# Reordering the SBUF allocations: large tensors moved to a 2 KiB boundary, the phase A scratch area permuted, and the per-pass parameter tables moved behind the hidden buffer

A Trainium2 kernel in raw Bass, reviewed for correctness before it was run.

## The reference

~~~python
import jax, jax.numpy as jnp
from jax import lax
import numpy as np
D_MODEL = 1024
BATCH = 1
SEQ = 512
DEPTH = 1
N_MEM = 256
POOL_WIDTH = D_MODEL
POOL_WINDOWS = (2, 4, 8, 16)
POOL_GROUPS = len(POOL_WINDOWS)
POOL_GROUP_DIM = POOL_WIDTH // POOL_GROUPS
LRU_WIDTH = D_MODEL
LRU_HEADS = 8
LRU_HEAD_DIM = LRU_WIDTH // LRU_HEADS
LRU_CONV = 4
LRU_C = 8.0
SCONV_WIDTH = D_MODEL
SCONV_K = 3
N_BRANCH = 3
SPLIT_POINTS = (POOL_WIDTH,
                POOL_WIDTH + LRU_WIDTH,
                POOL_WIDTH + LRU_WIDTH + SCONV_WIDTH,
                POOL_WIDTH + LRU_WIDTH + 2 * SCONV_WIDTH,
                POOL_WIDTH + LRU_WIDTH + 3 * SCONV_WIDTH)
IN_COLS = POOL_WIDTH + LRU_WIDTH + 3 * SCONV_WIDTH + N_BRANCH * D_MODEL
X_HEADS = 4
X_HEAD_DIM = D_MODEL // X_HEADS
D_FF = -(-8 * D_MODEL // (3 * 256)) * 256
ALPHA = (2 * DEPTH) ** 0.25
BETA = (8 * DEPTH) ** -0.25
LN_EPS = 1e-5
kernel_name = "hybrid_pool_rglru_shortconv_deepnorm"
def layer_norm(x, g, b):
    xf = x.astype(jnp.float32)
    mu = jnp.mean(xf, axis=-1, keepdims=True)
    var = jnp.mean(jnp.square(xf - mu), axis=-1, keepdims=True)
    y = (xf - mu) * lax.rsqrt(var + LN_EPS)
    return (y * g.astype(jnp.float32) + b.astype(jnp.float32)).astype(x.dtype)
def causal_depthwise_conv(u, w):
    k, c = w.shape
    return lax.conv_general_dilated(
        u, w[:, None, :].astype(u.dtype), window_strides=(1,),
        padding=((k - 1, 0),), dimension_numbers=("NWC", "WIO", "NWC"),
        feature_group_count=c)
def multiscale_pool(u, pool_w, pool_scale):
    bsz, s, _ = u.shape
    uf = u.astype(jnp.float32)
    cs = jnp.cumsum(uf, axis=1)
    count = jnp.arange(1, s + 1, dtype=jnp.float32)[None, :, None]
    outs = []
    for g, win in enumerate(POOL_WINDOWS):
        sl = slice(g * POOL_GROUP_DIM, (g + 1) * POOL_GROUP_DIM)
        c = cs[..., sl]
        lag = jnp.pad(c, ((0, 0), (win, 0), (0, 0)))[:, :s]
        outs.append((c - lag) / jnp.minimum(count, float(win)) - uf[..., sl])
    p = jnp.stack(outs, axis=2).astype(u.dtype)
    y = jnp.einsum("bsgc,gcd->bsgd", p, pool_w).reshape(bsz, s, POOL_WIDTH)
    return y * pool_scale
def rg_lru(u, conv_w, conv_b, w_r, b_r, w_i, b_i, lam):
    v = causal_depthwise_conv(u, conv_w) + conv_b
    bsz, s, _ = v.shape
    vh = v.reshape(bsz, s, LRU_HEADS, LRU_HEAD_DIM)
    r = jax.nn.sigmoid(jnp.einsum("bshc,hcd->bshd", vh, w_r).reshape(bsz, s, LRU_WIDTH) + b_r)
    i = jax.nn.sigmoid(jnp.einsum("bshc,hcd->bshd", vh, w_i).reshape(bsz, s, LRU_WIDTH) + b_i)
    log_a = -LRU_C * r.astype(jnp.float32) * jax.nn.softplus(-lam.astype(jnp.float32))
    a = jnp.exp(log_a)
    bterm = jnp.sqrt(-jnp.expm1(2.0 * log_a)) * (i * v).astype(jnp.float32)
    def combine(left, right):
        a1, b1 = left
        a2, b2 = right
        return a1 * a2, a2 * b1 + b2
    _, h = lax.associative_scan(combine, (a, bterm), axis=1)
    return h.astype(u.dtype)
def gated_short_conv(b_gate, c_gate, h, conv_w, w_out):
    return (b_gate * causal_depthwise_conv(c_gate * h, conv_w)) @ w_out
def hybrid_mixer(x, w_in, b_in, pool_w, pool_scale, lru_conv_w, lru_conv_b,
                 lru_w_r, lru_b_r, lru_w_i, lru_b_i, lru_lambda, lru_w_out,
                 sconv_w, sconv_w_out, w_mix_out):
    bsz, s, _ = x.shape
    z = x @ w_in + b_in
    z_pool, z_lru, z_b, z_c, z_h, z_gate = jnp.split(z, SPLIT_POINTS, axis=-1)
    y_pool = multiscale_pool(z_pool, pool_w, pool_scale)
    y_lru = rg_lru(z_lru, lru_conv_w, lru_conv_b, lru_w_r, lru_b_r,
                   lru_w_i, lru_b_i, lru_lambda) @ lru_w_out
    y_conv = gated_short_conv(z_b, z_c, z_h, sconv_w, sconv_w_out)
    gates = jax.nn.sigmoid(z_gate).reshape(bsz, s, N_BRANCH, D_MODEL)
    merged = (gates[:, :, 0] * y_pool + gates[:, :, 1] * y_lru
              + gates[:, :, 2] * y_conv)
    return merged @ w_mix_out
def memory_cross_attention(x, mem, w_q, w_k, w_v, w_o):
    bsz, s, _ = x.shape
    m = mem.shape[1]
    q = (x @ w_q).reshape(bsz, s, X_HEADS, X_HEAD_DIM)
    k = (mem @ w_k).reshape(bsz, m, X_HEADS, X_HEAD_DIM)
    v = (mem @ w_v).reshape(bsz, m, X_HEADS, X_HEAD_DIM)
    scores = jnp.einsum("bshd,bmhd->bhsm", q, k).astype(jnp.float32) * (X_HEAD_DIM ** -0.5)
    p = jax.nn.softmax(scores, axis=-1).astype(x.dtype)
    o = jnp.einsum("bhsm,bmhd->bshd", p, v).reshape(bsz, s, D_MODEL)
    return o @ w_o
def swiglu(x, w_gate, w_up, w_down):
    return (jax.nn.silu(x @ w_gate) * (x @ w_up)) @ w_down
def setup_inputs(seed: int = 0) -> dict:
    key = jax.random.key(seed)
    ks = jax.random.split(key, 28)
    def nrm(k, shape, scale):
        return jax.random.normal(k, shape, jnp.float32) * scale
    a0 = jax.random.uniform(ks[12], (DEPTH, LRU_WIDTH), jnp.float32, 0.9, 0.999)
    sig = a0 ** (1.0 / LRU_C)
    lru_lambda = jnp.log(sig) - jnp.log1p(-sig)
    return {
        "x": nrm(ks[0], (BATCH, SEQ, D_MODEL), 1.0),
        "mem": nrm(ks[1], (BATCH, N_MEM, D_MODEL), 1.0),
        "w_in": nrm(ks[2], (DEPTH, D_MODEL, IN_COLS), D_MODEL ** -0.5),
        "b_in": nrm(ks[3], (DEPTH, IN_COLS), 0.02),
        "pool_w": nrm(ks[4], (DEPTH, POOL_GROUPS, POOL_GROUP_DIM, POOL_GROUP_DIM), POOL_GROUP_DIM ** -0.5),
        "pool_scale": 1.0 + nrm(ks[5], (DEPTH, POOL_WIDTH), 0.1),
        "lru_conv_w": nrm(ks[6], (DEPTH, LRU_CONV, LRU_WIDTH), LRU_CONV ** -0.5),
        "lru_conv_b": nrm(ks[7], (DEPTH, LRU_WIDTH), 0.02),
        "lru_w_r": nrm(ks[8], (DEPTH, LRU_HEADS, LRU_HEAD_DIM, LRU_HEAD_DIM), LRU_HEAD_DIM ** -0.5),
        "lru_b_r": nrm(ks[9], (DEPTH, LRU_WIDTH), 0.02),
        "lru_w_i": nrm(ks[10], (DEPTH, LRU_HEADS, LRU_HEAD_DIM, LRU_HEAD_DIM), LRU_HEAD_DIM ** -0.5),
        "lru_b_i": nrm(ks[11], (DEPTH, LRU_WIDTH), 0.02),
        "lru_lambda": lru_lambda,
        "lru_w_out": nrm(ks[13], (DEPTH, LRU_WIDTH, D_MODEL), LRU_WIDTH ** -0.5),
        "sconv_w": nrm(ks[14], (DEPTH, SCONV_K, SCONV_WIDTH), SCONV_K ** -0.5),
        "sconv_w_out": nrm(ks[15], (DEPTH, SCONV_WIDTH, D_MODEL), SCONV_WIDTH ** -0.5),
        "w_mix_out": nrm(ks[16], (DEPTH, D_MODEL, D_MODEL), BETA * D_MODEL ** -0.5),
        "xa_w_q": nrm(ks[17], (DEPTH, D_MODEL, D_MODEL), D_MODEL ** -0.5),
        "xa_w_k": nrm(ks[18], (DEPTH, D_MODEL, D_MODEL), D_MODEL ** -0.5),
        "xa_w_v": nrm(ks[19], (DEPTH, D_MODEL, D_MODEL), BETA * D_MODEL ** -0.5),
        "xa_w_o": nrm(ks[20], (DEPTH, D_MODEL, D_MODEL), BETA * D_MODEL ** -0.5),
        "ffn_w_gate": nrm(ks[21], (DEPTH, D_MODEL, D_FF), D_MODEL ** -0.5),
        "ffn_w_up": nrm(ks[22], (DEPTH, D_MODEL, D_FF), D_MODEL ** -0.5),
        "ffn_w_down": nrm(ks[23], (DEPTH, D_FF, D_MODEL), BETA * D_FF ** -0.5),
        "ln_g": 1.0 + nrm(ks[24], (DEPTH, 3, D_MODEL), 0.05),
        "ln_b": nrm(ks[25], (DEPTH, 3, D_MODEL), 0.02),
    }
def reference(x, mem, w_in, b_in, pool_w, pool_scale, lru_conv_w, lru_conv_b,
              lru_w_r, lru_b_r, lru_w_i, lru_b_i, lru_lambda, lru_w_out,
              sconv_w, sconv_w_out, w_mix_out, xa_w_q, xa_w_k, xa_w_v, xa_w_o,
              ffn_w_gate, ffn_w_up, ffn_w_down, ln_g, ln_b):
    for l in range(DEPTH):
        mix = hybrid_mixer(x, w_in[l], b_in[l], pool_w[l], pool_scale[l],
                           lru_conv_w[l], lru_conv_b[l], lru_w_r[l], lru_b_r[l],
                           lru_w_i[l], lru_b_i[l], lru_lambda[l], lru_w_out[l],
                           sconv_w[l], sconv_w_out[l], w_mix_out[l])
        x = layer_norm(ALPHA * x + mix, ln_g[l, 0], ln_b[l, 0])
        xa = memory_cross_attention(x, mem, xa_w_q[l], xa_w_k[l], xa_w_v[l], xa_w_o[l])
        x = layer_norm(ALPHA * x + xa, ln_g[l, 1], ln_b[l, 1])
        ff = swiglu(x, ffn_w_gate[l], ffn_w_up[l], ffn_w_down[l])
        x = layer_norm(ALPHA * x + ff, ln_g[l, 2], ln_b[l, 2])
    return x
_drawn_inputs = setup_inputs
def setup_inputs(seed=0):
    import zlib
    import numpy as np
    out = dict(_drawn_inputs(seed))
    spreads = {}
    factors = {'lru_b_r': 64.0, 'lru_b_i': 50.336}
    for name, (base, spread) in spreads.items():
        noise = np.random.default_rng([zlib.crc32(name.encode()), seed]).standard_normal(out[name].shape)
        drawn = base * np.exp(spread * noise) if base else spread * noise
        out[name] = __import__('jax').numpy.asarray(drawn.astype(out[name].dtype))
    for name, factor in factors.items():
        out[name] = (out[name] * factor).astype(out[name].dtype)
    return out
~~~

## The kernel before

This version passed the check below.

Parts that the change does not touch are left out, as marked.

~~~python
from contextlib import ExitStack
import concourse.bass as bass
from concourse import mybir
ALU = mybir.AluOpType
ACT = mybir.ActivationFunctionType
AX = mybir.AxisListType
F32 = mybir.dt.float32
F32R = mybir.dt.float32r
P = 128
SPLIT_SLOTS = 4
RAW_SLOTS = 2
LOOKAHEAD = SPLIT_SLOTS - 1
LN_EPS = 1e-5
POOL_WINDOWS = (2, 4, 8, 16)
POOL_PAD = max(POOL_WINDOWS)
LRU_TAPS = 4
SCONV_TAPS = 3
TINY = 2.0 ** -100
(B_POOL, B_LRU, B_B, B_C, B_H, B_GATE0, B_GATE1, B_GATE2, POOL_SCALE, LRU_W0, LRU_W1, LRU_W2, LRU_W3,
 LRU_B, RATE_R_B, RATE_I_B, LAMBDA, SC_W0, SC_W1, SC_W2, DECAY, DECAY_EXP) = range(22)
class Signal:
    def __init__(self, sem, credit=0):
        self.sem, self.credit = sem, credit
    def done(self, n):
        return n + (1 + self.credit)
def hybrid_layer(nc, x, mem, w_in, b_in, pool_w, pool_scale, lru_conv_w, lru_conv_b, lru_w_r, lru_b_r,
                 lru_w_i, lru_b_i, lru_lambda, lru_w_out, sconv_w, sconv_w_out, w_mix_out, xa_w_q,
                 xa_w_k, xa_w_v, xa_w_o, ffn_w_gate, ffn_w_up, ffn_w_down, ln_g, ln_b, out):
    _, SEQ, D = x.shape
    M = mem.shape[1]
    FF = ffn_w_gate.shape[2]
    DEPTH = w_in.shape[0]
    ALPHA = (2 * DEPTH) ** 0.25
    KT = D // P
    TT = SEQ // P
    MT = M // P
    HT = FF // P
    HEADS = 4
    HD = D // HEADS
    SCORE_SCALE = float(HD) ** -0.5
    GROUPS = len(POOL_WINDOWS)
    COLS = 2048 // KT
    HALF = D // 2
    assert DEPTH == 1 and SEQ == 512 and COLS == 256 and HD == 256 and D == 1024
    A_BODY, B_BODY, F_BODY, G_BODY = 12, 20, 4, 4
    A_ITERS, B_ITERS, F_ITERS = GROUPS, KT // 4, HT // 2
    HEAD_STEPS = 6
    A0 = 0
    B0 = A0 + A_BODY * A_ITERS
    C0 = B0 + B_BODY * B_ITERS
    D0 = C0 + KT
    E0 = D0 + HEAD_STEPS * HEADS
    F0 = E0 + KT
    G0 = F0 + F_BODY * F_ITERS
    G_ITERS = (HT - 6) // G_BODY
    G_TAIL = HT - G_ITERS * G_BODY
    STEPS = G0 + HT
    POOL_STEPS = (0, 1, 2, 3)
    S_UNIT = 3
    with ExitStack() as ctx:
        def sb(name, shape, dt=F32, where=ctx):
            return where.enter_context(nc.sbuf_tensor(name, shape, dt))
        def signal(name, credit=0):
            return Signal(ctx.enter_context(nc.semaphore(name)), credit)
        ident = sb("ident", [P, P])
        par = sb("par", [P, DECAY_EXP + 1, KT])
        corr = sb("corr", [P, GROUPS, POOL_PAD])
        inv_win = sb("inv_win", [P, GROUPS])
        xT_h = sb("xT_h", [P, KT, SEQ], F32R)
        xT_l = sb("xT_l", [P, KT, SEQ], F32R)
        raw = sb("raw", [P, RAW_SLOTS, 2048])
        wh = sb("wh", [P, SPLIT_SLOTS, 1024], F32R)
        wl = sb("wl", [P, SPLIT_SLOTS, 1024], F32R)
        act32 = sb("act32", [P, KT, SEQ])
        cur = sb("cur", [P, DECAY_EXP + 1, 2])
        cur_b = sb("cur_b", [P, 3, 4])
        soft = sb("soft", [P, 8, KT])
        sums = sb("sums", [P, TT, 2])
        neg_mean = sb("neg_mean", [P, TT])
        squares = sb("squares", [P, TT])
        dev = sb("dev", [P, TT])
        eps = sb("eps", [P, 1])
        rstd = sb("rstd", [P, TT])
        row_max = sb("row_max", [P, TT])
        neg_max = sb("neg_max", [P, TT])
        row_sum = sb("row_sum", [P, TT])
        inv_sum = sb("inv_sum", [P, TT])
        with ExitStack() as scope:
            lru_h = sb("lru_h", [P, KT, SEQ], F32R, scope)
            lru_l = sb("lru_l", [P, KT, SEQ], F32R, scope)
            cnv_h = sb("cnv_h", [P, KT, SEQ], F32R, scope)
            cnv_l = sb("cnv_l", [P, KT, SEQ], F32R, scope)
        with ExitStack() as scope:
            sb("lru_first", [P, KT - 2, SEQ], F32, scope)
            u1 = sb("u1", [P, POOL_PAD + SEQ], F32, scope)
            sb("to_cnv_h", [P, (2 * KT + KT - 2) * SEQ - (KT - 2) * SEQ - (POOL_PAD + SEQ)], F32, scope)
            ra1 = sb("ra1", [P, 2, SEQ], F32, scope)
            sb("cnv_first", [P, KT - 2, SEQ], F32, scope)
            si1 = sb("si1", [P, 2, SEQ], F32, scope)
        st_h = sb("st_h", [P, SPLIT_SLOTS, SEQ], F32R)
        st_l = sb("st_l", [P, SPLIT_SLOTS, SEQ], F32R)
        gb = sb("gb", [P, 2, D])
        xnat = sb("xnat", [P, TT, D])
        kT_h = sb("kT_h", [P, 2, M], F32R)
        kT_l = sb("kT_l", [P, 2, M], F32R)
        v_h = sb("v_h", [P, 2, MT, HD], F32R)
        v_l = sb("v_l", [P, 2, MT, HD], F32R)
        qT_h = sb("qT_h", [P, 2, SEQ], F32R)
        qT_l = sb("qT_l", [P, 2, SEQ], F32R)
        probs = sb("probs", [P, TT, M])
        silu = probs[:].rearrange("p t m -> p (t m)").rearrange("p (l s) -> p l s", l=2)
        scaled = probs[:].rearrange("p t m -> p (t m)")
        with ExitStack() as scope:
            u = (sb("u", [P, POOL_PAD + SEQ], F32, scope)[:], u1[:])
            ws = (sb("ws", [P, SEQ], F32, scope)[:], act32[:, KT - 1, :])
            p_h = sb("p_h", [P, 2, SEQ], F32R, scope)
            p_l = sb("p_l", [P, 2, SEQ], F32R, scope)
            zl = sb("zl", [P, LRU_TAPS - 1 + SEQ], F32, scope)
            v = sb("v", [P, 2, SEQ], F32, scope)
            vr_h = sb("vr_h", [P, 2, SEQ], F32R, scope)
            vr_l = sb("vr_l", [P, 2, SEQ], F32R, scope)
            c = sb("c", [P, 2, SEQ], F32, scope)
            ch = sb("ch", [P, SCONV_TAPS - 1 + SEQ], F32, scope)
            o = sb("o", [P, 2, SEQ], F32, scope)
            rt = (sb("rt", [P, SEQ], F32, scope)[:], ra1[:, 0, :])
            ae = (sb("ae", [P, SEQ], F32, scope)[:], ra1[:, 1, :])
            sq = (sb("sq", [P, SEQ], F32, scope)[:], si1[:, 0, :])
            ig = (sb("ig", [P, SEQ], F32, scope)[:], si1[:, 1, :])
        with ExitStack() as scope:
            gates = sb("gates", [P, 3, 2, SEQ], F32, scope)
            memT_h = sb("memT_h", [P, KT, M], F32R, scope)
            memT_l = sb("memT_l", [P, KT, M], F32R, scope)
            mem_nat = sb("mem_nat", [P, MT, D], F32, scope)
            pT_h = sb("pT_h", [P, MT, SEQ], F32R, scope)
            pT_l = sb("pT_l", [P, MT, SEQ], F32R, scope)
        with ExitStack() as scope:
            rows = sb("rows", [P, 2, P], F32, scope)
            tok1 = sb("tok1", [P, POOL_PAD], F32, scope)
        hidden = sb("hidden", [P, HT, SEQ])
        ps = ctx.enter_context(nc.psum_tensor("ps", [P, 8, 512], F32))
        x_in = [ctx.enter_context(nc.semaphore(f"x_in{t}")) for t in range(TT)]
        rows_in = ctx.enter_context(nc.semaphore("rows_in"))
        rows_in_act = ctx.enter_context(nc.semaphore("rows_in_act"))
        first_in = ctx.enter_context(nc.semaphore("first_in"))
        raw_in = [ctx.enter_context(nc.semaphore(f"raw_in{n}")) for n in range(RAW_SLOTS)]
        small_in = ctx.enter_context(nc.semaphore("small_in"))
        mem_in = ctx.enter_context(nc.semaphore("mem_in"))
        res_in = ctx.enter_context(nc.semaphore("res_in"))
        gb_in = ctx.enter_context(nc.semaphore("gb_in"))
        stored = ctx.enter_context(nc.semaphore("stored"))
        consts = signal("consts")
        ident_set = signal("ident_set")
        iv_done = signal("iv_done", 2)
        weights_used = signal("weights_used", SPLIT_SLOTS)
        par_full = signal("par_full")
        xt_full = signal("xt_full")
        tok_full = signal("tok_full")
        scores_full = signal("scores_full")
        q_first = signal("q_first")
        pT_full = signal("pT_full")
        pv_full = signal("pv_full")
        w_hi = signal("w_hi")
        xt_hi = signal("xt_hi")
        soft_exp = signal("soft_exp")
        zl_full = signal("zl_full")
        v_tap0 = signal("v_tap0")
        vr_hi = signal("vr_hi")
        u_full = signal("u_full")
        p_hi = signal("p_hi", 2)
        c_full = signal("c_full")
        r_full = signal("r_full")
        i_full = signal("i_full", 2)
        t_full = signal("t_full")
        e_full = signal("e_full")
        sq_full = signal("sq_full")
        o_tap0 = signal("o_tap0")
        gate_full = signal("gate_full", 3)
        st_hi = signal("st_hi")
        squares_done = signal("squares_done")
        dev_full = signal("dev_full")
        kT_hi = signal("kT_hi")
        v_hi = signal("v_hi")
        q_hi = signal("q_hi")
        exp_done = signal("exp_done")
        pT_hi = signal("pT_hi")
        silu_full = signal("silu_full", 1)
        w_lo = signal("w_lo", SPLIT_SLOTS)
        xt_lo = signal("xt_lo")
        par_done = signal("par_done")
# ... lines 190 to 214 left out
        CONV, POOL, LRU, SCONV, OUT, LN = 3, 3, 8, 3, 3, 4
# ... lines 216 to 221 left out
        LOADS = {"A": (0, 0, 3, 2), "B": (12, 8, 5, 5), "C": (22, 18, 0, 0), "D": (24, 20, 0, 0),
                 "E": (30, 26, 0, 0), "F": (32, 28, 1, 1), "G": (43, 39, 1, 1)}
        FIRST = {"A": A0, "B": B0, "C": C0, "D": D0, "E": E0, "F": F0, "G": G0}
        BODY = {"A": A_BODY, "B": B_BODY, "C": 0, "D": 0, "E": 0, "F": F_BODY, "G": G_BODY}
# ... lines 226 to 236 left out
        def raw_part(phase, s):
            r, half = s // 2 % RAW_SLOTS, s % 2
            size = 512 if is_small(phase, s) else 1024
            return raw[:, r, half * size:(half + 1) * size], size
        def param_rows():
            def tiles(w):
# ... lines 243 to 253 left out
        def _(sp):
# ... lines 255 to 258 left out
            def slot(unit):
                return raw[:, unit % RAW_SLOTS, :]
            def col_slot(unit):
                return slot(unit).rearrange("p (k n) -> p k n", k=KT)
            def row_slot(unit):
                return slot(unit).rearrange("p (k n) -> p k n", k=2)
            for t in range(TT):
                sp.dma_start(act32[:].rearrange("p k s -> p (k s)")[:, t * D:(t + 1) * D],
                             x[0, t * P:(t + 1) * P, :]).then_inc(x_in[t], 16)
                if t == 1:
# ... lines 269 to 321 left out
        def _(pool):
# ... lines 323 to 330 left out
            def split(n):
                pool.wait_ge(w_hi.sem, w_hi.done(n))
                pool.wait_ge(w_lo.sem, w_lo.done(n - 1))
                src = raw[:, n // 2 % RAW_SLOTS, n % 2 * 1024:(n % 2 + 1) * 1024]
                nc.gpsimd.tensor_tensor(wl[:, n % SPLIT_SLOTS, :], src, wh[:, n % SPLIT_SLOTS, :].bitcast(F32),
                                        ALU.subtract).then_inc(w_lo.sem, 1)
            split(A0)
# ... lines 338 to 362 left out
        def _(pe):
# ... lines 364 to 369 left out
            def col_unit(phase, it, unit, bank, mh, ml, width=SEQ, first=None):
                for half in range(2):
                    s = 2 * unit + half
                    weights_ready(phase, it, s)
                    h_, l_ = (w[:, s % SPLIT_SLOTS, :].rearrange("p (k n) -> p k n", k=4) for w in (wh, wl))
                    for l in range(2):
                        for k in range(4):
# ... lines 377 to 391 left out
            pe.wait_ge(consts.sem, consts.done(0))
            x_nat0 = act32[:].rearrange("p k s -> p (k s)").rearrange("p (t d) -> p t d", t=TT)
            def keep_busy(n):
                for _ in range(n):
# ... lines 396 to 403 left out
            def half_tokens(phase, unit, bank, part, between):
                tokens = slice(part * SEQ // 2, (part + 1) * SEQ // 2)
                for half in range(2):
                    s = 2 * unit + half
                    if part == 0:
                        weights_ready(phase, 0, s)
                    h_, l_ = (w[:, s, :].rearrange("p (k n) -> p k n", k=4) for w in (wh, wl))
                    for l in range(2):
                        for k in range(4):
                            kk = 4 * half + k
                            last = mm3(ps[:, bank + l, tokens],
                                       h_[:, k, l * P:(l + 1) * P], l_[:, k, l * P:(l + 1) * P],
                                       xT_h[:, kk, tokens], xT_l[:, kk, tokens], kk == 0, kk == KT - 1)
                    if part == 1:
                        last.then_inc(weights_used.sem, 1)
                    if (part, s) in between:
                        between[(part, s)]()
            def a_pass(i, first=False):
# ... lines 422 to 432 left out
                else:
                    pe.wait_ge(i_full.sem, i_full.done(i * 2 - 2))
                    col_unit("A", i, 0, 0, xT_h, xT_l)
                pe.wait_ge(i_full.sem, i_full.done(i * 2 - 1))
                col_unit("A", i, 1, 2, xT_h, xT_l)
                pe.wait_ge(sconv_step.sem, sconv_step.done(i * (2 * SCONV) - SCONV))
                col_unit("A", i, 2, 4, xT_h, xT_l)
                weights_ready("A", i, 6)
                pe.wait_ge(p_lo.sem, p_lo.done(j1))
                pe.wait_ge(par_done.sem, par_done.done(0))
                pe.wait_ge(out_step.sem, out_step.done(i * (2 * OUT) - OUT))
                h_, l_ = (w[:, 2, 0:512].rearrange("p (k n) -> p k n", k=2) for w in (wh, wl))
                for l in range(2):
                    for k in range(2):
                        last = mm3(ps[:, 6 + l, :], h_[:, k, l * P:(l + 1) * P], l_[:, k, l * P:(l + 1) * P],
                                   p_h[:, k, :], p_l[:, k, :], k == 0, k == 1)
                last.then_inc(weights_used.sem, 1)
                weights_ready("A", i, 7)
                pe.wait_ge(vr_lo.sem, vr_lo.done(j1))
                pe.wait_ge(u_full.sem, u_full.done(j1))
                for l in range(2):
                    for g in range(2):
                        at = (2 * g + l) * P
                        last = mm3(ps[:, 2 * l + g, :], wh[:, 3, at:at + P], wl[:, 3, at:at + P],
                                   vr_h[:, l, :], vr_l[:, l, :], True, True)
                last.then_inc(weights_used.sem, 1)
                pe.wait_ge(c_full.sem, c_full.done(j1))
                col_unit("A", i, 4, 4, xT_h, xT_l)
                pe.wait_ge(ypool.sem, ypool.done(j1))
                col_unit("A", i, 5, 6, xT_h, xT_l)
            a_pass(0, first=True)
            with pe.Fori(1, A_ITERS) as i:
                a_pass(i)
            with pe.Fori(0, B_ITERS) as i:
                pe.wait_ge(i_full.sem, i_full.done(KT - 2))
                pe.wait_ge(merge_step.sem, merge_step.done(i * 20 + (merge_at(-1, 1, 1))))
                col_unit("B", i, 0, 0, xT_h, xT_l)
                pe.wait_ge(i_full.sem, i_full.done(KT - 1))
                pe.wait_ge(merge_step.sem, merge_step.done(i * 20 + (merge_at(-1, 3, 1))))
                col_unit("B", i, 1, 2, xT_h, xT_l)
                pe.wait_ge(sconv_step.sem, sconv_step.done(SCONV * (KT - 1)))
                pe.wait_ge(gate_full.sem, gate_full.done(i * 12 - 3))
                col_unit("B", i, 2, 4, xT_h, xT_l)
                pe.wait_ge(out_step.sem, out_step.done(OUT * KT - 1))
                pe.wait_ge(gate_full.sem, gate_full.done(i * 12 - 1))
# ... lines 478 to 481 left out
                pe.wait_ge(gate_full.sem, gate_full.done(i * 12 + 3))
                col_unit("B", i, 5, 2, xT_h, xT_l)
                pe.wait_ge(gate_full.sem, gate_full.done(i * 12 + 5))
                col_unit("B", i, 6, 4, xT_h, xT_l)
                pe.wait_ge(merge_step.sem, merge_step.done(i * 20 + merge_at(0, 1, 1)))
                col_unit("B", i, 7, 6, xT_h, xT_l)
                pe.wait_ge(merge_step.sem, merge_step.done(i * 20 + merge_at(0, 3, 1)))
                col_unit("B", i, 8, 0, lru_h, lru_l)
# ... lines 490 to 495 left out
            def accumulate_half(slot, bank, t, half, start, stop):
                return mm3(ps[:, bank + half, :],
                           st_h[:, slot, t * P:(t + 1) * P], st_l[:, slot, t * P:(t + 1) * P],
                           wh[:, slot, half * HALF:(half + 1) * HALF], wl[:, slot, half * HALF:(half + 1) * HALF],
                           start, stop)
            def accumulate(slot, bank, t, start, stop):
# ... lines 502 to 507 left out
            def k_outer(phase, it, s, stage, start):
                k_ready(phase, it, s, stage)
                for t in range(TT):
                    last = accumulate(s % SPLIT_SLOTS, 2 * t, t, start, False)
                last.then_inc(weights_used.sem, 1)
            def turn_next(phase, t):
# ... lines 514 to 517 left out
            def last_four(phase, s0, stage0, t, bank):
                if phase == "G" and t == TT - 1:
                    for half in range(2):
                        for n in range(4):
                            last = accumulate_half((s0 + n) % SPLIT_SLOTS, bank, t, half, False, n == 3)
                        if half == 0:
                            last.then_inc(tok_full.sem, 1)
                    last.then_inc(weights_used.sem, 1)
                    return
                for n in range(4):
                    if n == 2 and t >= 2 and phase != "G":
                        turn_next(phase, t - 2)
                    if t == 0:
                        k_ready(phase, 0, s0 + n, stage0 + n)
                    last = accumulate((s0 + n) % SPLIT_SLOTS, bank, t, False, n == 3)
                    if t == TT - 1:
                        last.then_inc(weights_used.sem, 1)
# ... lines 535 to 563 left out
            for h in range(HEADS):
# ... lines 565 to 577 left out
                for half in range(2):
# ... lines 579 to 581 left out
                    weights_ready("D", 0, s)
                    h_, l_ = (w[:, s % SPLIT_SLOTS, :].rearrange("p (k n) -> p k n", k=4) for w in (wh, wl))
                    for m in range(MT):
                        for k in range(4):
# ... lines 586 to 592 left out
                else:
                    turn_probs(h - 1)
                    pe.wait_ge(q_lo.sem, q_lo.done(2 * h - 1))
                col_unit("D", 0, 3 * h + 2, 4, xT_h, xT_l, first=q_first)
                if h:
                    pe.wait_ge(kT_lo.sem, kT_lo.done(2 * h + 1))
# ... lines 599 to 636 left out
            with pe.Fori(1, F_ITERS) as i:
                pe.wait_ge(silu_full.sem, silu_full.done(i * 2 - 1))
                col_unit("F", i, 0, 0, xT_h, xT_l)
                pe.wait_ge(h_full.sem, h_full.done(i * 2 - 1))
                col_unit("F", i, 1, 2, xT_h, xT_l)
            for k in range(G_BODY):
                k_ready("G", 0, k, 2 * KT + k)
# ... lines 644 to 658 left out
        def _(act):
            def split(phase, it, s):
                s += LOOKAHEAD
                act.wait_ge(weights_used.sem, weights_used.done(step_no(phase, it, s - SPLIT_SLOTS)))
                if is_small(phase, s):
                    act.wait_ge(small_in, 48 * (it + 1))
                elif s % 2 == 0:
                    wait_raw(act, phase, it, s // 2)
                src, size = raw_part(phase, s)
                nc.scalar.activation(wh[:, s % SPLIT_SLOTS, 0:size], src, ACT.Copy).then_inc(w_hi.sem, 1)
            def turned(first, t, bank, dst, width):
                for half in range(2):
# ... lines 671 to 677 left out
            def stage_c(k):
                stage(lambda: act.wait_ge(merge_step.sem, merge_step.done(merge_at(k // 2, 4, k % 2))),
                      act32[:, k, :], k, k % SPLIT_SLOTS)
            def stage_e(k):
                stage(lambda: act.wait_ge(ot_full.sem, ot_full.done(k)), act32[:, k, :], k, k % SPLIT_SLOTS)
            def deviation(n, t, bank):
                tile = n * TT + t
# ... lines 685 to 695 left out
            for t in range(TT):
                turned(2 * t, t, 2 * t, xT_h, P)
                if t == 0:
                    act.wait_ge(first_in, 16)
                    nc.scalar.activation(wh[:, 0, :], raw[:, 0, 0:1024], ACT.Copy).then_inc(w_hi.sem, 1)
                if t == 2:
                    wait_raw(act, "A", 0, 0)
                    nc.scalar.activation(wh[:, 1, :], raw[:, 0, 1024:2048], ACT.Copy).then_inc(w_hi.sem, 1)
            split("A", 0, -1)
            act.wait_ge(soft_step.sem, soft_step.done(1))
            nc.scalar.activation(soft[:, 2, :], soft[:, 1, :], ACT.Exp).then_inc(soft_exp.sem, 1)
            def gate_chains(i):
                act.wait_ge(weights_used.sem, weights_used.done(step_no("A", i, 7)))
                act.wait_ge(lru_step.sem, lru_step.done(i * (2 * LRU) - 1))
                for l in range(2):
                    nc.scalar.activation(rt[l], ps[:, 2 * l, :], ACT.Sigmoid,
                                         bias=cur[:, RATE_R_B, l:l + 1]).then_inc(r_full.sem, 1)
                    nc.scalar.activation(ig[l], ps[:, 2 * l + 1, :], ACT.Sigmoid,
                                         bias=cur[:, RATE_I_B, l:l + 1]).then_inc(i_full.sem, 1)
                for l in range(2):
                    act.wait_ge(r_full.sem, r_full.done(i * 2 + l))
                    nc.scalar.activation(ae[l], rt[l], ACT.Exp,
                                         scale=cur[:, DECAY_EXP, l:l + 1]).then_inc(e_full.sem, 1)
                for l in range(2):
                    act.wait_ge(e_full.sem, e_full.done(i * 2 + l))
                    nc.scalar.activation(rt[l], rt[l], ACT.Tanh,
                                         scale=cur[:, DECAY, l:l + 1]).then_inc(t_full.sem, 1)
                for l in range(2):
                    act.wait_ge(lru_step.sem, lru_step.done(i * (2 * LRU) + l))
                    nc.scalar.activation(sq[l], sq[l], ACT.Sqrt).then_inc(sq_full.sem, 1)
            split("A", 0, 0)
            with act.Fori(0, A_ITERS) as i:
                for s in range(A_BODY):
                    if s:
                        split("A", i, s)
                    if s in (2, 3):
# ... lines 732 to 737 left out
                        nc.scalar.activation(zl[:, LRU_TAPS - 1:], ps[:, l, :], ACT.Identity,
                                             bias=cur[:, B_LRU, l:l + 1]).then_inc(zl_full.sem, 1)
                        act.wait_ge(zl_full.sem, zl_full.done(j))
                        act.wait_ge(iv_done.sem, iv_done.done(j - 2))
                        nc.scalar.activation(v[:, l, :], zl[:, 0:SEQ], ACT.Identity,
                                             scale=cur[:, LRU_W0, l:l + 1],
                                             bias=cur[:, LRU_B, l:l + 1]).then_inc(v_tap0.sem, 1)
                    if s in (3, 4):
                        j = i * 2 + (s - 3)
                        act.wait_ge(conv_step.sem, conv_step.done(j * CONV + 2))
                        nc.scalar.activation(vr_h[:, s - 3, :], v[:, s - 3, :], ACT.Copy).then_inc(vr_hi.sem, 1)
                    if s == 4:
                        act.wait_ge(weights_used.sem, weights_used.done(step_no("A", i, 3)))
                        for l in range(2):
                            j = i * 2 + l
                            act.wait_ge(pool_step.sem, pool_step.done(j * POOL - 4))
                            nc.scalar.activation(u[l][:, POOL_PAD:], ps[:, 2 + l, :], ACT.Identity,
                                                 bias=cur[:, B_POOL, l:l + 1]).then_inc(u_full.sem, 1)
                        for l in range(2):
                            j = i * 2 + l
                            act.wait_ge(pool_step.sem, pool_step.done(j * POOL + 2))
                            nc.scalar.activation(p_h[:, l, :], ws[l], ACT.Copy).then_inc(p_hi.sem, 1)
                    if s in (6, 7):
                        l = s - 6
# ... lines 762 to 764 left out
                        nc.scalar.activation(c[:, l, :], ps[:, 4 + l, :], ACT.Identity,
                                             bias=cur[:, B_C, l:l + 1]).then_inc(c_full.sem, 1)
                    if s == 8:
                        gate_chains(i)
                    if s in (10, 11):
# ... lines 770 to 773 left out
                        nc.scalar.activation(o[:, l, :], ch[:, 0:SEQ], ACT.Identity,
                                             scale=cur[:, SC_W0, l:l + 1]).then_inc(o_tap0.sem, 1)
                split("A", i, A_BODY)
            def b_pass(i, last=False):
# ... lines 778 to 886 left out
            with act.Fori(0, G_ITERS) as i:
                for s in range(G_BODY):
                    split("G", i, s)
                    nc.scalar.activation(st_h[:, (s + LOOKAHEAD) % SPLIT_SLOTS, :],
                                         hidden[:, i * G_BODY + (s + LOOKAHEAD), :], ACT.Copy).then_inc(st_hi.sem, 1)
            for s in range(G_ITERS * G_BODY, HT - LOOKAHEAD):
                split("G", 0, s)
                nc.scalar.activation(st_h[:, (s + LOOKAHEAD) % SPLIT_SLOTS, :],
                                     hidden[:, s + LOOKAHEAD, :], ACT.Copy).then_inc(st_hi.sem, 1)
            for t in range(TT):
                deviation(2, t, 2 * t)
        @block.vector
        def _(dve):
            def split(phase, it, s):
                s += LOOKAHEAD
                dve.wait_ge(w_hi.sem, w_hi.done(step_no(phase, it, s)))
                src, size = raw_part(phase, s)
                slot = s % SPLIT_SLOTS
                nc.vector.tensor_tensor(wl[:, slot, 0:size], src, wh[:, slot, 0:size].bitcast(F32),
                                        ALU.subtract).then_inc(w_lo.sem, 1)
            def turned(first, t, bank, dst_h, dst):
# ... lines 908 to 961 left out
            for t in range(TT):
                turned(2 * t, t, 2 * t, xT_h, xT_l)
                if t == 2:
                    dve.wait_ge(w_lo.sem, w_lo.done(A0))
# ... lines 966 to 972 left out
            def soft_op(ins):
                ins.then_inc(soft_step.sem, 1)
                dve.wait_ge(soft_step.sem, soft_step.done(n_soft[0]))
                n_soft[0] += 1
            neg, z, den, f, f2, acc = (soft[:, n, :] for n in (0, 2, 3, 5, 6, 7))
            soft_op(nc.vector.tensor_scalar(neg, par[:, LAMBDA, :], -1.0, None, ALU.mult))
            soft_op(nc.vector.tensor_tensor(soft[:, 1, :], neg, par[:, LAMBDA, :], ALU.min))
            dve.wait_ge(soft_exp.sem, soft_exp.done(0))
            soft_op(nc.vector.tensor_scalar(den, z, 2.0, None, ALU.add))
            soft_op(nc.vector.reciprocal(soft[:, 4, :], den))
            soft_op(nc.vector.tensor_tensor(f, z, soft[:, 4, :], ALU.mult))
            soft_op(nc.vector.tensor_tensor(f2, f, f, ALU.mult))
            soft_op(nc.vector.tensor_scalar(acc, f2, 1.0 / 17, None, ALU.mult))
# ... lines 986 to 990 left out
            soft_op(nc.vector.scalar_tensor_tensor(out=par[:, DECAY, :], in0=acc, scalar=8.0, in1=neg,
                                                   op0=ALU.mult, op1=ALU.add))
            soft_op(nc.vector.tensor_scalar(par[:, DECAY_EXP, :], par[:, DECAY, :], -2.0, None, ALU.mult))
            for l in range(2):
                nc.vector.memset(u[l][:, 0:POOL_PAD], 0.0).then_inc(pads.sem, 1)
# ... lines 996 to 999 left out
            def conv_taps(i, l):
                j = i * 2 + l
                dve.wait_ge(v_tap0.sem, v_tap0.done(j))
                for k in range(1, LRU_TAPS):
                    if k > 1:
                        dve.wait_ge(conv_step.sem, conv_step.done(j * CONV + (k - 2)))
                    nc.vector.scalar_tensor_tensor(out=v[:, l, :], in0=zl[:, k:k + SEQ],
                                                   scalar=cur[:, LRU_W0 + k, l:l + 1], in1=v[:, l, :],
                                                   op0=ALU.mult, op1=ALU.add).then_inc(conv_step.sem, 1)
            def v_low(i, l):
                dve.wait_ge(vr_hi.sem, vr_hi.done(i * 2 + l))
                nc.vector.tensor_tensor(vr_l[:, l, :], v[:, l, :], vr_h[:, l, :].bitcast(F32),
                                        ALU.subtract).then_inc(vr_lo.sem, 1)
            def pool_tile(i, l):
# ... lines 1014 to 1028 left out
            def pool_low(i, l):
                dve.wait_ge(p_hi.sem, p_hi.done(i * 2 + l))
                nc.vector.tensor_tensor(p_l[:, l, :], ws[l], p_h[:, l, :].bitcast(F32),
                                        ALU.subtract).then_inc(p_lo.sem, 1)
            def lru_clamp(i):
# ... lines 1034 to 1066 left out
            def sconv(i, l):
# ... lines 1068 to 1071 left out
                nc.vector.scalar_tensor_tensor(out=ch[:, SCONV_TAPS - 1:], in0=ps[:, 4 + l, :],
                                               scalar=cur[:, B_H, l:l + 1], in1=c[:, l, :], op0=ALU.add,
                                               op1=ALU.mult).then_inc(sconv_step.sem, 1)
                dve.wait_ge(o_tap0.sem, o_tap0.done(j))
                for k in range(1, SCONV_TAPS):
                    if k > 1:
                        dve.wait_ge(sconv_step.sem, sconv_step.done(j * SCONV + (k - 1)))
                    nc.vector.scalar_tensor_tensor(out=o[:, l, :], in0=ch[:, k:k + SEQ],
                                                   scalar=cur[:, SC_W0 + k, l:l + 1], in1=o[:, l, :],
                                                   op0=ALU.mult, op1=ALU.add).then_inc(sconv_step.sem, 1)
            def conv_out(i, l):
# ... lines 1083 to 1085 left out
                dve.wait_ge(sconv_step.sem, sconv_step.done(j * SCONV + 2))
                nc.vector.scalar_tensor_tensor(out=o[:, l, :], in0=ps[:, 6 + l, :], scalar=cur[:, B_B, l:l + 1],
                                               in1=o[:, l, :], op0=ALU.add, op1=ALU.mult).then_inc(out_step.sem, 1)
                hi, lo = (b[:, bass.ds(j, 1), :].rearrange("p k s -> p (k s)") for b in (cnv_h, cnv_l))
# ... lines 1090 to 1094 left out
            with dve.Fori(0, A_ITERS) as i:
                lag_at = dve.snap(POOL_PAD - (POOL_WINDOWS[0] << i))
                nc.vector.tensor_scalar(cur[:], par[:, :, bass.ds(i * 2, 2)], 1.0, None,
                                        ALU.mult).then_inc(cur_set.sem, 1)
                dve.wait_ge(cur_set.sem, cur_set.done(i))
                for s in range(A_BODY):
# ... lines 1101 to 1113 left out
                    if s == 7:
                        for l in range(2):
                            if l == 0:
                                dve.wait_ge(weights_used.sem, weights_used.done(step_no("A", i, 6)))
                            nc.vector.tensor_scalar(
                                act32[:, bass.ds(i * 2 + l, 1), :].rearrange("p k s -> p (k s)"),
                                ps[:, 6 + l, :], cur[:, POOL_SCALE, l:l + 1], None, ALU.mult).then_inc(ypool.sem, 1)
                    if s == 8:
                        lru_clamp(i)
# ... lines 1123 to 1131 left out
            def b_pass(i, last=False):
                nc.vector.tensor_scalar(cur_b[:], par[:, B_GATE0:B_GATE2 + 1, bass.ds(i * 4, 4)], 1.0, None,
                                        ALU.mult).then_inc(cur_b_set.sem, 1)
                def merge(q, step):
                    for l in range(2):
                        g0, g1, g2 = (gates[:, m, l, :] for m in range(3))
                        y = act32[:, bass.ds(i * 4 + (2 * q + l), 1), :].rearrange("p k s -> p (k s)")
                        before = merge_step.done(i * 20 + merge_at(q, step - 1, l))
                        if step == 0:
# ... lines 1141 to 1169 left out
                if last:
                    for k in range(LOOKAHEAD):
                        stage(act32[:, k, :], k, k)
                else:
                    split("B", i, B_BODY)
# ... lines 1175 to 1181 left out
            for s in range(5):
                split("C", 0, s)
                k = s + LOOKAHEAD
                stage(act32[:, k, :], k, k % SPLIT_SLOTS)
            layer_norm(0, 0, 0)
            layer_norm(0, 1, 2)
            turned(12, 0, 0, xT_h, xT_l)
            layer_norm(0, 2, 4)
            turned(14, 1, 2, xT_h, xT_l)
            layer_norm(0, 3, 6)
            def maxima(h):
# ... lines 1193 to 1212 left out
            def weighed(h):
                for d in range(2):
                    dve.wait_ge(pv_full.sem, pv_full.done(2 * h + d))
                    nc.vector.tensor_copy(act32[:, 2 * h + d, :], ps[:, d, :]).then_inc(ot_full.sem, 1)
            for h in range(HEADS):
                base = HEAD_STEPS * h
                for s in range(HEAD_STEPS):
                    if h or s > 2:
                        split("D", 0, base + s)
                    if s == 2:
# ... lines 1223 to 1226 left out
                        if h == 0:
                            turned(16, 2, 4, xT_h, xT_l)
                            dve.wait_ge(w_lo.sem, w_lo.done(D0 + POOL_STEPS[-1]))
                            split("D", 0, 1)
                            split("D", 0, 2)
                            turned(18, 3, 6, xT_h, xT_l)
                    if s == 4:
                        for m in range(MT):
# ... lines 1235 to 1240 left out
                if h == HEADS - 1:
                    for k in range(4):
                        stage(act32[:, k, :], KT + k, k)
                for d in range(2):
                    dve.wait_ge(q_hi.sem, q_hi.done(2 * h + d))
# ... lines 1246 to 1255 left out
            for s in range(1, 5):
                split("E", 0, s)
                k = s + LOOKAHEAD
                stage(act32[:, k, :], KT + k, k % SPLIT_SLOTS)
            layer_norm(1, 0, 2)
            layer_norm(1, 1, 4)
            turned(20, 0, 2, xT_h, xT_l)
            layer_norm(1, 2, 6, lambda: turned(22, 1, 4, xT_h, xT_l))
            layer_norm(1, 3, 0)
            turned(24, 2, 6, xT_h, xT_l)
            turned(26, 3, 0, xT_h, xT_l)
            def gate_and_up(i, first=0, stages=0, bank=2):
                for s in range(first, F_BODY):
# ... lines 1269 to 1281 left out
            with dve.Fori(0, G_ITERS) as i:
                for s in range(G_BODY):
                    split("G", i, s)
                    k = s + LOOKAHEAD
                    stage(hidden[:, bass.ds(i * G_BODY + k, 1), :].rearrange("p k s -> p (k s)"),
                          i * G_BODY + (2 * KT + k), k % SPLIT_SLOTS)
            for s in range(G_ITERS * G_BODY, HT - LOOKAHEAD):
                split("G", 0, s)
# ... lines 1290 to 1293 left out
_INS = ["x", "mem", "w_in", "b_in", "pool_w", "pool_scale", "lru_conv_w", "lru_conv_b", "lru_w_r", "lru_b_r",
        "lru_w_i", "lru_b_i", "lru_lambda", "lru_w_out", "sconv_w", "sconv_w_out", "w_mix_out", "xa_w_q",
        "xa_w_k", "xa_w_v", "xa_w_o", "ffn_w_gate", "ffn_w_up", "ffn_w_down", "ln_g", "ln_b"]
def kernel(**inputs):
# ... lines 1298 to 1302 left out
    for name in _INS:
        a = np.ascontiguousarray(inputs[name])
        arrays[f"in_{name}"] = a
        args.append(nc.dram_tensor(f"in_{name}", a.shape, mybir.dt.from_np(a.dtype), kind="ExternalInput").ap())
    out = nc.dram_tensor("out", arrays["in_x"].shape, F32, kind="ExternalOutput").ap()
# ... lines 1308 to 1310 left out
~~~

## The change

The change rearranges SBUF so that the large matmul operands (`xT_h`, `xT_l`, `wh`, `wl`, the LRU and convolution planes, `p_h`, `p_l`, `vr_h`, `vr_l`) start on 2 KiB boundaries. The small tables go first and are padded by `to_2k`. The operand pairs come first in the phase A scratch scope, ahead of the odd-sized buffers. `cur` and `soft` move to the end of memory, with `past_ig` carrying them beyond the longest user of the shared scratch area. No instruction or semaphore changes.

~~~diff
--- before.py
+++ after.py
@@ -65,17 +65,9 @@
         ident = sb("ident", [P, P])
         par = sb("par", [P, DECAY_EXP + 1, KT])
         corr = sb("corr", [P, GROUPS, POOL_PAD])
         inv_win = sb("inv_win", [P, GROUPS])
-        xT_h = sb("xT_h", [P, KT, SEQ], F32R)
-        xT_l = sb("xT_l", [P, KT, SEQ], F32R)
-        raw = sb("raw", [P, RAW_SLOTS, 2048])
-        wh = sb("wh", [P, SPLIT_SLOTS, 1024], F32R)
-        wl = sb("wl", [P, SPLIT_SLOTS, 1024], F32R)
-        act32 = sb("act32", [P, KT, SEQ])
-        cur = sb("cur", [P, DECAY_EXP + 1, 2])
         cur_b = sb("cur_b", [P, 3, 4])
-        soft = sb("soft", [P, 8, KT])
         sums = sb("sums", [P, TT, 2])
         neg_mean = sb("neg_mean", [P, TT])
         squares = sb("squares", [P, TT])
         dev = sb("dev", [P, TT])
@@ -84,8 +76,15 @@
         row_max = sb("row_max", [P, TT])
         neg_max = sb("neg_max", [P, TT])
         row_sum = sb("row_sum", [P, TT])
         inv_sum = sb("inv_sum", [P, TT])
+        sb("to_2k", [P, 8])
+        xT_h = sb("xT_h", [P, KT, SEQ], F32R)
+        xT_l = sb("xT_l", [P, KT, SEQ], F32R)
+        raw = sb("raw", [P, RAW_SLOTS, 2048])
+        wh = sb("wh", [P, SPLIT_SLOTS, 1024], F32R)
+        wl = sb("wl", [P, SPLIT_SLOTS, 1024], F32R)
+        act32 = sb("act32", [P, KT, SEQ])
         with ExitStack() as scope:
             lru_h = sb("lru_h", [P, KT, SEQ], F32R, scope)
             lru_l = sb("lru_l", [P, KT, SEQ], F32R, scope)
             cnv_h = sb("cnv_h", [P, KT, SEQ], F32R, scope)
@@ -110,16 +109,16 @@
         probs = sb("probs", [P, TT, M])
         silu = probs[:].rearrange("p t m -> p (t m)").rearrange("p (l s) -> p l s", l=2)
         scaled = probs[:].rearrange("p t m -> p (t m)")
         with ExitStack() as scope:
+            p_h = sb("p_h", [P, 2, SEQ], F32R, scope)
+            p_l = sb("p_l", [P, 2, SEQ], F32R, scope)
+            vr_h = sb("vr_h", [P, 2, SEQ], F32R, scope)
+            vr_l = sb("vr_l", [P, 2, SEQ], F32R, scope)
             u = (sb("u", [P, POOL_PAD + SEQ], F32, scope)[:], u1[:])
             ws = (sb("ws", [P, SEQ], F32, scope)[:], act32[:, KT - 1, :])
-            p_h = sb("p_h", [P, 2, SEQ], F32R, scope)
-            p_l = sb("p_l", [P, 2, SEQ], F32R, scope)
             zl = sb("zl", [P, LRU_TAPS - 1 + SEQ], F32, scope)
             v = sb("v", [P, 2, SEQ], F32, scope)
-            vr_h = sb("vr_h", [P, 2, SEQ], F32R, scope)
-            vr_l = sb("vr_l", [P, 2, SEQ], F32R, scope)
             c = sb("c", [P, 2, SEQ], F32, scope)
             ch = sb("ch", [P, SCONV_TAPS - 1 + SEQ], F32, scope)
             o = sb("o", [P, 2, SEQ], F32, scope)
             rt = (sb("rt", [P, SEQ], F32, scope)[:], ra1[:, 0, :])
@@ -136,8 +135,11 @@
         with ExitStack() as scope:
             rows = sb("rows", [P, 2, P], F32, scope)
             tok1 = sb("tok1", [P, POOL_PAD], F32, scope)
         hidden = sb("hidden", [P, HT, SEQ])
+        sb("past_ig", [P, 32])
+        cur = sb("cur", [P, DECAY_EXP + 1, 2])
+        soft = sb("soft", [P, 8, KT])
         ps = ctx.enter_context(nc.psum_tensor("ps", [P, 8, 512], F32))
         x_in = [ctx.enter_context(nc.semaphore(f"x_in{t}")) for t in range(TT)]
         rows_in = ctx.enter_context(nc.semaphore("rows_in"))
         rows_in_act = ctx.enter_context(nc.semaphore("rows_in_act"))
~~~

## The check

The check is the build for the chip, then a run in the instruction-level simulator with its race detector on. The run must end, and the outputs must be finite and agree with the reference within bounds. The ways it can end:

A. it passes
B. a data race: two accesses to the same memory (SBUF, PSUM or DRAM) that nothing orders, a PSUM bank conflict among them
C. a semaphore race: a wait that different increments can meet, or an increment or clear that is not ordered with a wait and can change what the wait sees
D. deadlock or hang: instructions wait on each other for ever, whether the build finds the cycle, the simulator stops, or the run times out
E. NaN or inf turns up in an output or on the way
F. wrong values: finite, but they differ from the reference by more than the check allows
G. a read of memory that was never written or still holds another tile's data, or an access out of bounds
H. the build refuses the kernel: no space, an operand or instruction that the hardware rules do not allow, or a check of the builder such as low-precision accumulation
I. the chip stops the program with an error

## The review, before the run

Only addresses change. The risks are therefore overlaps that did not exist before, waits that were sufficient only for the old overlaps, and space. Offsets below are bytes per partition, assuming allocations padded to 32 bytes.

**`cur` and `soft` against the scratch scope (least trusted).**
- These two used to overlap nothing. They now follow `hidden`, which starts at the base of the phase A scratch scope.
- That scope holds four operand pairs (16384), `u` 2112, `ws` 2048, `zl` 2060 padded to 2080, `v` 4096, `c` 4096, `ch` 2056 padded to 2080, `o` 4096 and four 2048-byte planes. The total is 45184.
- `hidden` is 22·2048 = 45056 and `past_ig` is 128, so `cur` starts at 45184, exactly where `ig` ends. There is no overlap, and no slack.
- With 64-byte padding the scope would end at 45248 and `ig[0]` would overwrite `cur`. The filler sizes point to 32: the small tables come to 1888, and `to_2k` makes 1920. That reaches 2048 if 128 bytes lie in front, which is an inference. With 64-byte padding they come to 2304 before anything in front, already past 2 KiB.
- The gates scope is 45056 and stays below `cur`.

**Space.** The end is about 2048 + 6·16384 + 65536 + 45184 + 192 + 256 = 211520. The old peak was about 211488. The Trainium skill's SBUF page gives about 208 KiB (212992) usable on trn2.

**`rows` and `tok1` (0–1088).**
- They lay under `u[0]` and now lie under `p_h[:, 0, :]`.
- ACT wrote `u` after `weights_used` of step 3. It writes `p_h` later in the same queue, and additionally after `pool_step.done(j * POOL + 2)`. Every ordering that protected the old overlap also precedes the new one.
- The pad memset of `u[0]` no longer touches `rows`.

**`gates` (0–12288).**
- Previously it covered `u`, `ws`, `p_h` and nearly all of `p_l`. Now it covers `p_h`, `p_l` and `vr_h` exactly. The new pair is `gates[:, 2]` over `vr_h`.
- The readers of `vr_h` are DVE in `v_low` and PE in step A7. PE waits `vr_lo.done(j1)` before A7.
- ACT, which produces the gates, has already run `gate_chains(3)`, with `act.wait_ge(weights_used.sem, weights_used.done(step_no("A", i, 7)))`. Both readers are therefore ordered before the first gate write.
- For `p_h` and `p_l`, PE waits `p_lo` before step 6, which comes before step 7.

**`memT_h` (12288–20480) and `memT_l` (20480–28672).**
- `memT_h` now covers `vr_l`, `u[0]` and most of `ws[0]`. `memT_l` covers the tail of `ws[0]`, then `zl`, `v` and the start of `c`.
- PE's last read of `vr_l` is covered by the same A7 wait.
- The `u` and `ws` reads finish through `pool_step`, `p_hi` and `p_lo`, before A6.
- ACT's read of `zl` is waited by DVE through `v_tap0`, and its read of `v` through `vr_hi`.
- Another reader of `v` is the product behind `iv_done`. Its body is not shown, but the LRU scan on DVE must consume it before `memT` can be written.

**Unmoved inside the scratch area.** `c`, `ch`, `o`, `rt`, `ae`, `sq` and `ig` keep their relative offsets. The overlaps of `mem_nat` and the `pT` pair with them are therefore unchanged.

**The 65536-byte region.**
- `st_h` through `probs` still sum to 65536, equal to the four LRU and convolution planes.
- `ra1` is still at 45056 and `si1` at 61440 in that region. `u1` is 2112, a multiple of 32.

**Initialisation.** The pads of `u`, `zl` and `ch` are written through the tensors themselves, so they follow the move. Nothing overwrites them during phase A before their last use. `to_2k` and `past_ig` are never read.

**Semaphores, PSUM, numerics.** Counts, waits, banks, dtypes and operation order are untouched. All tensors still start at partition 0 with 4-byte alignment.

The remaining doubt is the exact padding rule and an aliasing use in the lines left out.

A 0.91, B 0.04, C 0.01, D 0.01, E 0.005, F 0.01, G 0.005, H 0.01, I 0.00

Forecast: A

## The result

The version passed the check. It also gave the right result on a Trainium2 chip.

## An earlier try

An earlier version of this change failed with a data race:

~~~text
RaceCondition: Single-core race (core 0)
WRITE(ig) without proper synchronization with prior op READ(cur) which is Activation instruction #33, but this WRITE is only synchronized with Activation instructions through #30.
Prior Instruction I-3920 : ACT Activation wait:S[sconv_step]>=R[Activation_tmp_3851] out=[dt.float32@c_set:[[1024, 128], [1, 512]]] in=[dt.float32@ps_set+2048:[[4096, 128], [1, 512]], dt.float32@cur_set+6:[[44, 128], [1, 1]], 1, 0] func=ActivationFunctionType.Identity  update:S[c_full]++1
Current Instruction I-3942 : ACT Activation out=[dt.float32@ig_set:[[512, 128], [1, 512]]] in=[dt.float32@ps_set+512:[[4096, 128], [1, 512]], dt.float32@cur_set+30:[[44, 128], [1, 1]], 1, 0] func=ActivationFunctionType.Sigmoid  update:S[i_full]++1
~~~

From that version to this one:

~~~diff
--- before.py
+++ after.py
@@ -130,18 +130,19 @@
             memT_h = sb("memT_h", [P, KT, M], F32R, scope)
             memT_l = sb("memT_l", [P, KT, M], F32R, scope)
             mem_nat = sb("mem_nat", [P, MT, D], F32, scope)
             pT_h = sb("pT_h", [P, MT, SEQ], F32R, scope)
             pT_l = sb("pT_l", [P, MT, SEQ], F32R, scope)
         with ExitStack() as scope:
             rows = sb("rows", [P, 2, P], F32, scope)
             tok1 = sb("tok1", [P, POOL_PAD], F32, scope)
         hidden = sb("hidden", [P, HT, SEQ])
+        sb("past_ig", [P, 32])
         cur = sb("cur", [P, DECAY_EXP + 1, 2])
         soft = sb("soft", [P, 8, KT])
         ps = ctx.enter_context(nc.psum_tensor("ps", [P, 8, 512], F32))
         x_in = [ctx.enter_context(nc.semaphore(f"x_in{t}")) for t in range(TT)]
         rows_in = ctx.enter_context(nc.semaphore("rows_in"))
         rows_in_act = ctx.enter_context(nc.semaphore("rows_in_act"))
         first_in = ctx.enter_context(nc.semaphore("first_in"))
         raw_in = [ctx.enter_context(nc.semaphore(f"raw_in{n}")) for n in range(RAW_SLOTS)]
         small_in = ctx.enter_context(nc.semaphore("small_in"))
~~~

## Which parts matter

Each of these was run through the same check:

- the change without its part at lines 69 to 77 (from `xT_h = sb("xT_h", [P, KT, SEQ], F32R)`) of the kernel before: was refused by the build ("ValueError: Tensor name 'xT_h' already used (TensorDebugInfo(tensor_name='xT_h', format='NHC', shape=VecI64([128, 8, 512]))) /   line 1318, in kernel: hybrid_layer(nc, *args, out) /   line 89, in hybrid_layer: xT_h = sb("xT_h", [P, KT, SEQ], F32R)")
- the change without its part at lines 114 to 121 (from `u = (sb("u", [P, POOL_PAD + SEQ], F32, scope)[:], u1[:])`) of the kernel before: passed the check

## Why

Only addresses change here, so the pass depends on which tensors share bytes and what orders them. Offsets below are bytes per partition from the start of the phase A scratch scope. Sizes are taken as padded to 32 bytes.

**`cur` behind the scratch scope.**
- The scope is the four pairs `p_h`, `p_l`, `vr_h`, `vr_l` (16384), `u` 2112, `ws` 2048, `zl` 2060 padded to 2080, `v` 4096, `c` 4096, `ch` 2056 padded to 2080, `o` 4096 and `rt`, `ae`, `sq`, `ig` at 2048 each. It ends at 45184.
- `hidden` starts at the same base and takes 22 · 2048 = 45056, so `ig` reaches 128 bytes past it.
- In the kernel before, nothing was allocated there. Now `cur` and `soft` follow, and `sb("past_ig", [P, 32])` adds exactly 128 bytes. `cur` starts at 45184, where `ig` ends.

The earlier try decides this point. It differs only in lacking `past_ig`, and the detector stopped it on `WRITE(ig)` against `READ(cur)`. There `cur` started at 45056, and its first 32 floats (rows 0 to 15) lay under the end of `ig`. The read at `cur_set+6` is `cur[:, B_C, 0:1]`.

An added wait would not have been a repair. `ig[0]` would still replace `cur[:, RATE_I_B, 1:2]` (float 31) before the sigmoid that writes `ig[1]` reads it. It would also replace `B_H`, which `sconv` reads. This is inferred, not run.

`soft` was clear even then: it would have started at 45248, past the end of `ig`.

**Padding.** Padding to 64 bytes would end the scope at 45248, and `past_ig` would be too small. The pass with `cur` directly behind `past_ig` fits 32-byte padding. It does not exclude a finer rule.

**`gates` over `vr_h`, bytes 8192 to 12288.**
- `vr_h` is read by DVE in `v_low` and by PE in step 7 of phase A. PE runs `pe.wait_ge(vr_lo.sem, vr_lo.done(j1))` before that step.
- ACT passes `act.wait_ge(weights_used.sem, weights_used.done(step_no("A", i, 7)))` in `gate_chains` before phase B.
- The lines that write `gates` are left out, so the order of the writes follows the printed part plus the clean detector run.

**`memT_h` and `memT_l`.** Bytes 12288 to 28672 now lie over `vr_l`, `u[0]`, `ws[0]`, `zl`, `v` and the start of `c`. For writes by ACT, the same step 7 wait covers PE's read of `vr_l`; the lines that write the `memT` pair are left out. One reader of `v`, the product behind `iv_done`, is left out, and the clean run stands in for it.

**Order of the scratch scope.** The run without lines 114 to 121 keeps the old order and passes too. The permutation is therefore not needed for correctness. It leaves the total at 45184 and `ig` in place, so `past_ig` fits either way.

**The other left-out run.** Leaving out the removal at lines 69 to 77 was refused with "Tensor name 'xT_h' already used". It shows only that the removal and the later declarations belong together.

**Not settled.** `to_2k` brings the small tables to 1920 bytes. Whether 128 bytes lie in front, so that `xT_h` starts at 2048, is not shown. No run shows what the alignment gains.

## On a chip

This version gave the right result on a Trainium2 chip, which confirms that the layout fits and shows no collision that spoiled the output in that run. A single chip run is weaker evidence about ordering than the race detector, because an unordered pair can happen to land well. Nothing shown says whether the 2 KiB placement changes the speed.

## The review in hindsight

The review was right, and its first item decided it. It summed the scratch scope to 45184, set that against `hidden` at 45056 plus `past_ig` at 128, and found that `cur` begins exactly where `ig` ends. The earlier try failed for want of exactly that 128-byte tensor, with `ig` and `cur` as the two parties, so the place named as least trusted was the true risk.

The review also tied the safety to the padding rule, and saw that 64-byte padding would put `ig[0]` over `cur`. Its support for 32 bytes was the sum of the small tables, marked as an inference. The pass rules out the 64-byte case.

The walks through `gates`, `memT_h` and `rows` used waits that are printed; the walk through `memT_l` also leaned on a reader of `v` whose body is left out. The run with the old scratch order also passes, so neither order of that area was the deciding matter.

## What to carry to other kernels

When tensors are moved in a layout where scopes share memory, add up every scope that starts at the same base and take the longest, not the one declared last. A tensor placed directly behind a shorter scope lies under the tail of the longer one: here 128 bytes decided between a data race and a pass. Include the allocator's padding of odd-sized tensors in the sum. If the later tensor is live at the same time as the tail, separate the addresses, since a wait would only order the overwriting of live data.
